# A change to a kernel

A Trainium2 kernel in raw Bass. Each change is traced through the code before it is run; then its result is given, and at the end why.

## The inputs

From the reference program:

~~~python
D_MODEL = 1024
BATCH = 1
SEQ = 1024
DEPTH = 1
ML_H = 4
ML_HD = D_MODEL // 8
ML_W = ML_H * ML_HD
ML_CONV = 4
ML_CHUNK = 64
ATT_H = 8
ATT_KV = 2
ATT_HD = 64
ATT_W = ATT_H * ATT_HD
WINDOW = 128
ATT_BLOCK = WINDOW
ROPE_THETA = 10000.0
MIX_W = ML_W + ATT_W
IN_COLS = 4 * ML_W + 2 * ML_H + ATT_W + 2 * ATT_KV * ATT_HD
D_FF = 2816
FFN_CONV = 3
N_MOD = 6
RMS_EPS = 1e-6
HEAD_DIM = 64
N_Q_HEADS = 8
N_KV_HEADS = 2
Q_PER_KV = N_Q_HEADS // N_KV_HEADS
ATTN_WIDTH = N_Q_HEADS * HEAD_DIM
KV_WIDTH = N_KV_HEADS * HEAD_DIM
ROPE_PAIRS = HEAD_DIM // 4
Q_BLOCK = 128
POOL_WINDOWS = (2, 4, 8, 16)
N_POOL_GROUPS = len(POOL_WINDOWS)
POOL_WIDTH = D_MODEL - ATTN_WIDTH
POOL_GROUP_DIM = POOL_WIDTH // N_POOL_GROUPS
MIX_WIDTH = ATTN_WIDTH + POOL_WIDTH
IN_WIDTH = ATTN_WIDTH + 2 * KV_WIDTH + POOL_WIDTH
D_FF_2 = ((8 * D_MODEL // 3 + 255) // 256) * 256
GRID_W = 64
EPS = 1e-6
_drawn_inputs = setup_inputs
def setup_inputs(seed=0):
    out = dict(first_inputs(seed))
    for name, value in second_inputs(seed + 1).items():
        if name != "x":
            out[name + "_2"] = value
    return out
def setup_inputs(seed=0):
    import zlib
    import numpy as np
    out = dict(_drawn_inputs(seed))
    spreads = {}
    factors = {'pre_mix_g': 3.751,
     'ml_conv_b': 8.0,
     'ml_i_b': 200.0,
     'ml_norm_g': 7.46,
     'attn_sinks': 8.0,
     'attn_norm_g': 4.042,
     'post_mix_g': 3.787,
     'pre_ffn_g': 2.773,
     'ffn_conv_b': 6.994,
     'post_ffn_g': 3.962,
     'norm1_g_2': 2.774,
     'q_norm_g_2': 8.0,
     'k_norm_g_2': 8.0,
     'pool_b_2': 6.442,
     'pool_scale_2': 3.127,
     'norm2_g_2': 7.709}
    for name, (base, spread) in spreads.items():
        noise = np.random.default_rng([zlib.crc32(name.encode()), seed]).standard_normal(out[name].shape)
        drawn = base * np.exp(spread * noise) if base else spread * noise
        out[name] = __import__('jax').numpy.asarray(drawn.astype(out[name].dtype))
    for name, factor in factors.items():
        out[name] = (out[name] * factor).astype(out[name].dtype)
    return out
~~~

## The kernel

This version passes the check below. Parts that the changes do not touch are left out, as marked.

~~~python
import math
from contextlib import ExitStack
import concourse.bass as bass
from concourse import mybir
F32 = mybir.dt.float32
F32R = mybir.dt.float32r
ALU = mybir.AluOpType
ACT = mybir.ActivationFunctionType
AX = mybir.AxisListType
P = 128
D = 1024
T = 1024
DK = D // P
NB = T // P
HALF = 512
FF = 2816
FT = FF // P
# ... lines 18 to 54 left out
    def half(self, mul=1, add=0):
        return At(self.off // 2, self.i, self.per // 2).val(mul, add)
# ... lines 57 to 79 left out
def block_kernel(nc, a, out):
    ctx = ExitStack()
    with ctx:
# ... lines 83 to 120 left out
        with nc.sbuf_tensor("chunk_work", [P, DK * T], F32) as chunk_work:
            pass
        hhi = sb("hhi", [P, DK, T], F32R)
        with nc.sbuf_tensor("lead_work", [P, DK * T], F32) as lead_work:
            pass
        hlo = sb("hlo", [P, DK, T], F32R)
# ... lines 127 to 226 left out
        def half(h):
            return slice(h * HALF, (h + 1) * HALF)
        def product_by_tiles(pe, acc, w, between, passed=None):
            s = w.off % RING
            pe.wait_ge(lo_done, w.val(add=1 + RAW))
            for k in range(DK):
# ... lines 233 to 242 left out
                elif passed:
# ... lines 244 to 321 left out
        class Norm:
# ... lines 323 to 338 left out
            def act_rstd(self, act, r):
                nc.scalar.activation(self.rstd[r], self.sums[r], ACT.Ln, bias=eps, scale=1.0 / D).then_inc(self.log_done, 1)
                act.wait_ge(self.log_done, r + 1)
                nc.scalar.activation(self.rstd[r], self.rstd[r], ACT.Exp, scale=-0.5).then_inc(self.rstd_done, 1)
            def act(self, act):
                last = self.rounds - 1
                if last == 1:
                    self.act_rstd(act, 0)
# ... lines 347 to 406 left out
        with nc.Block("setup") as block:
# ... lines 408 to 498 left out
            def _(act):
# ... lines 500 to 527 left out
                norm_mix.act_rstd(act, 0)
# ... lines 529 to 558 left out
        class HalfNorm:
            def __init__(self, name, src, gain, shift, full, y=None, y_gain=None, x_in=None, x_back=None,
# ... lines 561 to 567 left out
                self.added = [sem(f"{name}_squares_added{r}") for r in range(self.rounds)]
# ... lines 569 to 598 left out
            def square(self, act, r, k, h, src):
                tok = self.columns(r, k, h)
                if r == 1:
                    act.wait_ge(self.x_sum, h * DK + k + 1)
                if k >= 3 and not (r == 0 and k == DK - 1):
                    act.wait_ge(self.added[r], self.n_added(r, k - 2, h))
                nc.scalar.activation(cbuf[:, self.slot(r, k), tok], src[:, tok], ACT.Square).then_inc(self.squared[r], 1)
            def x_squares(self, act, h, ks):
                for k in ks:
                    self.square(act, 1, k, h, self.src[:, k, :])
            def add_squares(self, pool, r, h, ks):
                for k in ks:
# ... lines 611 to 613 left out
                    if k > 1:
                        pool.wait_ge(self.added[r], self.n_added(r, k - 1, h))
                    nc.gpsimd.tensor_tensor(total, total, cbuf[:, self.slot(r, k), tok], ALU.add).then_inc(self.added[r], 1)
            def pe_sums(self, pe, r, h):
                first = self.n_total(r)
                pe.wait_ge(self.added[r], self.n_added(r, first - 1, h))
# ... lines 620 to 627 left out
            def act_rstd(self, act, r, h):
                act.wait_ge(self.summed[r], h + 1)
                root = self.rstd(r, h)
                nc.scalar.activation(root, self.sums(r, h), ACT.Ln, bias=eps, scale=1.0 / D).then_inc(self.log_done, 1)
                self.logs += 1
                act.wait_ge(self.log_done, self.logs)
                nc.scalar.activation(root, root, ACT.Exp, scale=-0.5).then_inc(self.rstd_done[r], 1)
            def dve_y(self, dve, h, ks):
                tok, n0 = half(h), h * DK
                for k in ks:
                    if k == 0:
                        dve.wait_ge(self.rstd_done[0], h + 1)
                    if k < DK:
                        if k >= 2:
                            dve.wait_ge(self.x_sum, n0 + k - 1)
                        nc.vector.scalar_tensor_tensor(out=self.scaled_y[h][k % 2], in0=self.y[:, k, tok],
                                                       scalar=self.y_gain(k), in1=self.rstd(0, h), op0=ALU.mult,
                                                       op1=ALU.mult).then_inc(self.y_scaled, 1)
                    if k == 1 and h == 0:
                        dve.wait_ge(self.x_back, 16 * self.back_parts)
                    if k >= 1:
                        dve.wait_ge(self.y_scaled, n0 + k)
                        nc.vector.tensor_tensor(self.src[:, k - 1, tok], self.x_in[:, k - 1, tok],
                                                self.scaled_y[h][(k - 1) % 2], ALU.add).then_inc(self.x_sum, 1)
# ... lines 652 to 782 left out
        def in_sp(sp):
# ... lines 784 to 786 left out
            for t in range(4, N_IN + 4):
# ... lines 788 to 799 left out
                if t == N_IN - 1:
                    sp.wait_ge(rows_stored, 16)
                    sp.wait_ge(late_reduced, 6 - ADA_FIRST)
                    for c in range(0, NB, 2):
                        two = slice(c * P, (c + 2) * P)
                        sp.dma_start(row_bc[:, :, two], rows_dram[:, two].partition_broadcast(P))\
# ... lines 806 to 850 left out
        def in_act(act):
# ... lines 852 to 856 left out
            for t in range(N_IN):
# ... lines 858 to 880 left out
                elif kind == "conv":
                    if t < 10:
                        act.wait_ge(spilled[t % 4], 48 if t >= 8 else 32)
                    elif t < 12:
# ... lines 885 to 890 left out
                elif kind == "v":
# ... lines 892 to 916 left out
        def in_dve(dve):
# ... lines 918 to 964 left out
            for t in range(N_IN):
# ... lines 966 to 990 left out
                for m in late_at(t):
# ... lines 992 to 995 left out
                    elif seg >= 2:
# ... lines 997 to 1305 left out
        def attention(name, full, stage, ka, va, mix=None, following=None):
# ... lines 1307 to 1427 left out
            with nc.Block(name) as block:
# ... lines 1429 to 1492 left out
                def _(act):
# ... lines 1494 to 1511 left out
                    def body(n, more):
                        for e in range(per_n):
# ... lines 1514 to 1529 left out
                            elif gr is not None:
# ... lines 1531 to 1534 left out
                        elif not more:
# ... lines 1536 to 1774 left out
        class Mix:
            def __init__(self):
                self.squared, self.added, self.summed, self.log_done, self.rstd_done = (
# ... lines 1778 to 1794 left out
            def pool_add(self, pool, pair, h=0):
                total = self.square_of(h, 2 * pair)
                pool.wait_ge(self.squared, 4 * h + 2 * pair + 2)
                nc.gpsimd.tensor_tensor(total, total, self.square_of(h, 2 * pair + 1), ALU.add).then_inc(self.added, 1)
# ... lines 1799 to 1801 left out
            def pe_sum(self, pe, h):
                for pair in range(2):
                    pe.wait_ge(self.added, 2 * h + pair + 1)
# ... lines 1805 to 1910 left out
        class OutFirst(OutProjection):
            def take(self, act, t, h, acc):
                tok = slice(0, T) if t < 4 else half(h)
                self.norm.square(act, 0, t, h, acc)
                return nc.scalar.activation(y1[:, t, tok], acc[:, tok], ACT.Copy)
            def act(self, act):
# ... lines 1917 to 1933 left out
                norm.act_rstd(act, 0, 0)
                norm.x_squares(act, 0, range(0, 1))
                second(0)
                split(0)
                norm.x_squares(act, 0, range(1, 4))
                second(1)
                split(1)
                norm.x_squares(act, 0, range(4, DK))
                second(2)
                split(2)
                norm.act_rstd(act, 1, 0)
# ... lines 1945 to 1949 left out
                norm.act_rstd(act, 0, 1)
                norm.act_operands(act, 0, range(7, DK))
                norm.x_squares(act, 1, range(DK))
                norm.act_rstd(act, 1, 1)
                norm.act_operands(act, 1, range(DK))
            def dve(self, dve):
# ... lines 1956 to 1961 left out
                norm.dve_y(dve, 0, range(0, 4))
                split(0)
                norm.dve_y(dve, 0, range(4, 8))
                split(1)
                norm.dve_y(dve, 0, range(8, DK + 1))
# ... lines 1967 to 1970 left out
                norm.dve_y(dve, 1, range(DK + 1))
# ... lines 1972 to 1986 left out
        class SplitFeedForward:
            PAIRS = FT
            Q = FT // 2
# ... lines 1990 to 2001 left out
            COL1 = 1
            def __init__(self, name, base, y, lead, norm, gate_w, val_w, v0, down_w, finish):
                self.base, self.y, self.lead, self.norm, self.finish = base, y, lead, norm, finish
                self.gate_w, self.val_w, self.v0, self.down_w = gate_w, val_w, v0, down_w
                self.F = {x: sem(f"{name}_{x}") for x in (
                    "raw0", "raw1", "wsum", "whi", "wlo", "tsum", "thi", "tlo", "mm", "gate", "first", "copied", "summed", "hsum",
                    "stored", "tstored", "dload0", "dload1", "dsum", "dstored", "usum", "mixed", "unit0", "unit1", "unit2", "unit3", "hi", "lo", "mm2",
                    "taken", "added", "xadd", "x_in0", "x_in1", "x_in2", "x_in3")}
                self.hid_blocks = nc.dram_tensor(name + "_blocks", (7, self.Q, P, HALF), F32, kind="Internal").ap()
                self.down_sums = nc.dram_tensor(name + "_sums", (self.Q, P, HALF), F32, kind="Internal").ap()
                over_hi, over_lo = (v[:, :].rearrange("p (k t) -> p k t", t=T) for v in (chunk_work, lead_work))
                self.th, self.tl, self.x_in = sum_hi, sum_lo, over_hi
                self.sums = [ar(64, HALF), ar(66, HALF), ar(68, HALF), shared[:, 2048:2560]]
                self.hid = [over_hi[:, 2 * i:2 * i + 2, half(1)] for i in range(2)]
                at = ((base + 3) % RING) * D + HALF
                self.tb = [over_lo[:, i, half(1)] for i in range(3)] + [row_lo[:, at:at + HALF]]
                self.second = [over_lo[:, 4 + i, half(0)] for i in range(4)]
                self.rows3 = [[over_lo[:, i, half(0)] for i in range(3)],
                              [over_lo[:, 3, half(0)], over_lo[:, 3, half(1)], row_hi[:, at:at + HALF]]]
# ... lines 2021 to 2045 left out
            def summed(self, eng, n, what):
                at = {"u2": 0 if n else 1, "u4": 2, "c22": 3, "c21": 4, "product0": 5, "c12": 6,
                      "product1": 7 if n == self.PAIRS - 3 else 8}[what]
                eng.wait_ge(self.F["summed"], 7 * n + at)
            def added(self, eng, i, n):
                eng.wait_ge(self.F["added"], 4 * {1: 0, 3: 1, 4: 2, 5: 3, 6: 4}[i] + n + 1)
# ... lines 2052 to 2063 left out
            def m_free(self, eng, u):
                if u < 8:
                    eng.wait_ge(self.F["mm"], 7 * (self.PAIRS - 3) + (2, 3, 5, 6)[u // 2])
                else:
                    eng.wait_ge(self.F["mm2"], self.multiplied2(u - 8))
            def w_free(self, eng, u):
                if u < 7:
                    eng.wait_ge(self.F["mm"], 7 * (self.PAIRS - 3) + u + 1)
# ... lines 2072 to 2080 left out
            def row(self, n, col):
                return self.y[:, n, half(self.COL1 if col == 1 else 1 - self.COL1)]
# ... lines 2083 to 2089 left out
            def store_hidden(self, sp, q):
                F = self.F
                if q == 0:
                    sp.wait_ge(F["first"], 2)
                else:
                    self.summed(sp, 2 * q - 1, "product1")
                he, ho = self.hid
                one, two = self.COL1, 1 - self.COL1
                for i, v in ((0, he[:, one, :]), (1, ho[:, one, :]), (2, ho[:, two, :])):
                    sp.dma_start(self.hid_blocks[i, q], v).then_inc(F["stored"], 16)
            def store_hidden_sums(self, sp, q):
                F = self.F
                sp.wait_ge(F["hsum"], 4 * q + 4)
                for i, v in enumerate(self.tb):
                    sp.dma_start(self.hid_blocks[3 + i, q], v).then_inc(F["tstored"], 16)
# ... lines 2105 to 2119 left out
            def load_unit(self, sp, u):
# ... lines 2121 to 2129 left out
                sp.dma_start(shared[:, s * HALF:(s + 1) * HALF], self.hid_blocks[block, q]).then_inc(F["unit" + str(s)], 16)
            def sp(self, sp):
# ... lines 2132 to 2137 left out
                for j in range(2, self.PAIRS):
                    if j + 2 < self.PAIRS:
# ... lines 2140 to 2142 left out
                    if j % 2 == 0:
                        self.store_hidden(sp, j // 2 - 1)
                        self.store_hidden_sums(sp, j // 2 - 1)
                sp.wait_ge(F["wlo"], 7 * (self.PAIRS - 2))
                sp.wait_ge(F["stored"], 48 * (self.Q - 1))
                for u in range(self.UNITS):
                    if u == 9:
                        self.store_hidden(sp, self.Q - 1)
                    elif u == self.Q - 1:
                        sp.wait_ge(F["stored"], 48 * self.Q)
                    elif u == self.Q + 1:
                        self.store_hidden_sums(sp, self.Q - 1)
                    elif u == 2 * self.Q:
# ... lines 2156 to 2158 left out
                    if turn == 0 and 0 <= q < self.Q:
                        if q == 0:
                            sp.wait_ge(F["mm"], 7 * (self.PAIRS - 3) + 1)
# ... lines 2162 to 2164 left out
                    if u in self.X_UNITS:
                        if u == self.X_UNITS[0]:
                            sp.wait_ge(F["mm"], 7 * (self.PAIRS - 2))
# ... lines 2168 to 2175 left out
            def pe_pair(self, pe, j):
                F, n = self.F, j - 2
                for e in range(7):
# ... lines 2179 to 2185 left out
                    elif e == 1 and n >= 2:
                        self.summed(pe, n - 2, "u4")
                    elif e == 2:
# ... lines 2189 to 2192 left out
                    elif e == 3:
                        self.copied(pe, n, "c1")
                    elif e == 4:
                        self.summed(pe, n, "u2")
                    elif e == 5:
                        self.copied(pe, n, "c7")
                    elif e == 6 and n >= 2:
# ... lines 2200 to 2211 left out
            def pe_unit(self, pe, u):
# ... lines 2213 to 2215 left out
                if q == 0 and i in (0, 2):
                    self.c11_out(pe, self.PAIRS - 4 + i // 2)
                    self.summed(pe, self.PAIRS - 4 + i // 2, "c12")
                fresh = q == 0 and i != 1
                for n in range(4):
                    if q == 0:
                        if i in (1, 4):
                            pe.wait_ge(F["taken"], n + (1 if i == 1 else 5))
                        elif i > 2:
                            self.added(pe, {3: 1, 5: 3, 6: 4}[i], n)
# ... lines 2226 to 2235 left out
            def pe_last_units(self, pe):
                F, a, b = self.F, self.UNITS - 2, self.UNITS - 1
                pe.wait_ge(F["lo"], 2 * b + 2)
                for n in range(4):
                    if n == 3 and self.finish:
                        self.added(pe, 6, 0)
# ... lines 2242 to 2244 left out
            def pe(self, pe):
# ... lines 2246 to 2248 left out
                for j in range(2, self.PAIRS):
                    self.pe_pair(pe, j)
                self.pe_units(pe)
            def pe_units(self, pe):
                for u in range(self.UNITS - 2):
                    self.pe_unit(pe, u)
                    b = u - 6 * self.Q - 4
                    if b == 0:
                        self.added(pe, 5, 3)
# ... lines 2258 to 2260 left out
                    elif b == NB // 2:
                        self.finish.pe_right(pe)
                self.pe_last_units(pe)
                for n in range(1, 4):
                    self.added(pe, 6, n)
# ... lines 2266 to 2308 left out
            def act(self, act):
                F, last = self.F, self.PAIRS - 1
# ... lines 2311 to 2324 left out
                for j in range(2, self.PAIRS):
# ... lines 2326 to 2337 left out
                    else:
                        self.summed(act, n - 2, "product1")
# ... lines 2340 to 2363 left out
            def dve_first(self, dve, p):
# ... lines 2365 to 2367 left out
                nc.vector.tensor_tensor(self.hid[p], acc, g, ALU.mult).then_inc(self.F["first"], 1)
            def dve_product(self, dve, j, h):
# ... lines 2370 to 2375 left out
                else:
                    if j % 2 == 0:
                        dve.wait_ge(F["stored"], 48 * (j // 2))
                    self.copied(dve, n, "g2")
                    self.summed(dve, n, "c22")
                nc.vector.tensor_tensor(self.hid[j % 2][:, h, :], self.gate_of(j)[:, half(h)], self.val_of(j)[:, half(h)],
# ... lines 2382 to 2387 left out
                nc.vector.tensor_tensor(g, g, self.bank(j, 3), ALU.add).then_inc(F["summed"], 1)
# ... lines 2389 to 2403 left out
            def dve_ended(self, dve, i):
                F = self.F
                if i in (None, 0, 2):
                    return
                if i == 1:
                    dve.wait_ge(F["x_in0"], 64)
                for n in range(4):
                    dve.wait_ge(F["mm2"], self.ended(i, n))
                    up_n, down_n = self.out_bank(up, n), self.out_bank(down, n)
                    c11, c12, c21, c22 = self.row(n, 1), self.row(n, 0), self.row(4 + n, 1), self.row(4 + n, 0)
                    if i == 1:
                        nc.vector.tensor_tensor(c11, self.x_in[:, n, half(1)], up_n, ALU.add).then_inc(F["added"], 1)
                    elif i == 3:
                        dve.wait_ge(F["taken"], n + 1)
                        nc.vector.tensor_tensor(c12, c12, up_n, ALU.add).then_inc(F["added"], 1)
                    elif i == 4:
                        self.added(dve, 3, n)
                        nc.vector.tensor_tensor(c22, c12, down_n, ALU.add)
                        dve.wait_ge(F["xadd"], n + 1)
                        nc.vector.tensor_tensor(c21, c21, down_n, ALU.add).then_inc(F["added"], 1)
                        self.added(dve, 4, n)
                        nc.vector.tensor_tensor(c21, c21, c12, ALU.add).then_inc(F["mixed"], 1)
                    elif i == 5:
                        nc.vector.tensor_tensor(c12, c12, up_n, ALU.add)
                        dve.wait_ge(F["xadd"], 4 + n + 1)
                        nc.vector.tensor_tensor(c22, c22, up_n, ALU.add).then_inc(F["added"], 1)
                    else:
                        dve.wait_ge(F["xadd"], 8 + n + 1)
                        nc.vector.tensor_tensor(c12, c12, down_n, ALU.add).then_inc(F["added"], 1)
            def dve(self, dve):
                F, last = self.F, self.PAIRS - 1
# ... lines 2435 to 2445 left out
                for j in range(2, self.PAIRS):
# ... lines 2447 to 2459 left out
                    nc.vector.tensor_tensor(v[:, half(0)], g[:, half(1)], self.bank(j, 1), ALU.add).then_inc(F["summed"], 1)
# ... lines 2461 to 2466 left out
                    nc.vector.tensor_tensor(g[:, half(1)], g[:, half(1)], self.bank(j, 1), ALU.add).then_inc(F["summed"], 1)
                    self.summed(dve, n, "u4")
                    self.copied(dve, n, "c7")
                    nc.vector.tensor_tensor(v[:, half(1)], v[:, half(1)], g[:, half(1)], ALU.add).then_inc(F["summed"], 1)
                    ahead(4)
                    dve.wait_ge(F["mm"], 7 * n + 6)
                    nc.vector.tensor_tensor(v[:, half(0)], v[:, half(0)], self.bank(j, 2), ALU.add).then_inc(F["summed"], 1)
# ... lines 2474 to 2478 left out
                for u in range(7, self.UNITS):
                    self.dve_ended(dve, self.ends_at(u))
                    self.dve_unit_sum(dve, u + 1)
                    self.dve_unit(dve, u)
                self.dve_ended(dve, 6)
# ... lines 2484 to 2507 left out
            def pool_hidden(self, pool, q):
                F, (he, ho) = self.F, self.hid
                if q == 0:
                    pool.wait_ge(F["first"], 2)
                else:
                    self.summed(pool, 2 * q - 1, "product1")
                    pool.wait_ge(F["tstored"], 64 * q)
                t1, t2, t3, t4 = self.tb
                b11, b12, b21, b22 = he[:, self.COL1, :], he[:, 1 - self.COL1, :], ho[:, self.COL1, :], ho[:, 1 - self.COL1, :]
# ... lines 2517 to 2520 left out
            def pool_down(self, pool, q):
                F, (a11, a21, a22) = self.F, self.rows3[q % 2]
                pool.wait_ge(F["dload" + str(q % 2)], 48 * (q // 2 + 1))
                self.pool_link(pool, "dsum", 2 * q + 1, nc.gpsimd.tensor_tensor(a22, a21, a22, ALU.add))
                nc.gpsimd.tensor_tensor(a22, a22, a11, ALU.subtract).then_inc(F["dsum"], 1)
            def pool(self, pool):
# ... lines 2527 to 2531 left out
                for j in range(2, self.PAIRS):
                    if j + 1 < self.PAIRS:
                        self.pool_weights(pool, j + 1)
                    if j % 2 == 0:
                        self.pool_hidden(pool, j // 2 - 1)
                self.pool_down(pool, 0)
                self.pool_hidden(pool, self.Q - 1)
                for q in range(1, self.Q):
                    self.pool_down(pool, q)
                for part, ready in ((1, None), (2, 4), (3, 5)):
                    at, h = self.X_PARTS[part]
                    pool.wait_ge(F["x_in" + str(part)], 64)
                    for n in range(4):
                        if ready:
                            self.added(pool, ready, n)
                        else:
                            pool.wait_ge(F["taken"], 4 + n + 1)
                        r = self.row(at + n, h)
                        nc.gpsimd.tensor_tensor(r, r, self.x_in[:, at + n, half(h)], ALU.add).then_inc(F["xadd"], 1)
        band_park = nc.dram_tensor("band_park", (P, 2, 2 * P), F32, kind="Internal").ap()
        class ConvFeedForward(SplitFeedForward):
            COL1 = 0
            TAIL = ("x_in", "tap0", "step0", "conv0", "tap", "step", "conv", "gelu", "prod", "band")
            def __init__(self, name, *args):
                super().__init__(name, *args)
                self.F.update({x: sem(f"{name}_{x}") for x in self.TAIL})
                at = ((self.base + 3) % RING) * D + HALF
                over_lo = lead_work[:, :].rearrange("p (k t) -> p k t", t=T)
                self.conv_gate = [over_lo[:, 3, half(1)], row_hi[:, at:at + HALF]]
                self.rows3 = [[over_lo[:, i, half(0)] for i in range(3)],
                              [over_lo[:, 3, half(0)], over_lo[:, 4, half(1)], over_lo[:, 5, half(1)]]]
                self.tail = None
            def col(self, nm, j, off=0):
                return par[:, PAR[nm] + off + j:PAR[nm] + off + j + 1]
            def tapped(self, eng, n, what):
                eng.wait_ge(self.F["tap"], 5 * n + {"g0": 1, "edge": 2, "v1": 3, "v0": 4, "g1": 5}[what])
            def convolved(self, eng, n, what):
                eng.wait_ge(self.F["conv"], 4 * n + {"g0": 1, "v1": 2, "v0": 3, "g1": 4}[what])
            def copied(self, eng, n, what):
                eng.wait_ge(self.F["copied"], 2 * n + {"c1": 1, "c7": 2}[what])
            def summed(self, eng, n, what):
                if what == "product1":
                    eng.wait_ge(self.F["prod"], 2 * n + 2)
                else:
                    eng.wait_ge(self.F["summed"], 5 * n + {"u2": 1, "u4": 2, "c22": 3, "c21": 4, "c12": 5}[what])
            def classical_out(self, pe, p, t):
                pe.wait_ge(self.F["conv0"], 2 * p + t + 1)
            def c11_out(self, pe, n):
                self.convolved(pe, n, "g0")
            def classical(self, p, t):
                return quad[2 * p + t][:, :], (self.val_of if t else self.gate_of)(p)
# ... lines 2583 to 2588 stand in the diff
                sp.dma_start(band_park, bandR[:, :, :].bitcast(F32)).then_inc(F["band"], 16)
                sp.wait_ge(F["band"], 16)
                self.load_pair(sp, 2)
                self.norm.park(sp)
                sp.wait_ge(lo_done, self.base + 4 + RAW)
                self.load_pair(sp, 3)
                for j in range(2, self.PAIRS):
                    if j + 2 < self.PAIRS:
                        sp.wait_ge(F["wlo"], 7 * (j - 2) + 6)
                        sp.wait_ge(F["wsum"], 4 * (j - 2) + 4)
                        self.load_pair(sp, j + 2)
                    if j % 2 == 0:
                        self.store_hidden(sp, j // 2 - 1)
                        self.store_hidden_sums(sp, j // 2 - 1)
# ... lines 2603 to 2614 stand in the diff
                    q, turn = divmod(u - 3, 3)
# ... lines 2616 to 2623 stand in the diff
                    if 3 * self.Q < u <= 3 * self.Q + 16:
                        k, h = (u - 3 * self.Q - 1) % 8, (u - 3 * self.Q - 1) // 8
                        sp.dma_start(x_back[:, k, half(h)], x_park[:, k, half(h)]).then_inc(x_back2, 16)
                    if u == 60:
                        for t in range(2):
                            load(sp, At(T_IN2 + t), tile_source(At(T_IN2 + t)))
                for t in range(2, 4):
                    load(sp, At(T_IN2 + t), tile_source(At(T_IN2 + t)))
                sp.wait_ge(F["mm2"], self.ended(6, 3))
                sp.wait_ge(F["lo"], 2 * self.UNITS)
                sp.dma_start(bandR[:, :, :].bitcast(F32), band_park).then_inc(F["band"], 16)
                self.tail.park(sp)
# ... lines 2636 to 2642 stand in the diff
                self.tail.pe_sums(pe, 1, 0)
            def act_taps(self, act, p):
                act.wait_ge(self.norm.scaled, 2 * DK)
                for t in range(2):
                    multiplied(act, At(self.base + 2 * p + t))
                    src, c = self.classical(p, t)
                    nc.scalar.activation(c, src, ACT.Identity, scale=self.col("ffn_conv_w2", p, FT * t),
                                         bias=self.col("ffn_conv_b", p, FT * t)).then_inc(self.F["tap0"], 1)
            def act_first_gelu(self, act, p):
                act.wait_ge(self.F["conv0"], 2 * p + 1)
                c = self.gate_of(p)
                nc.scalar.activation(c, c, ACT.Gelu_apprx_tanh).then_inc(self.F["gate"], 1)
            def act_tap(self, act, j, what, src):
                off = FT if what[0] == "v" else 0
                nc.scalar.activation(self.conv_out(j, what), src, ACT.Identity, scale=self.col("ffn_conv_w2", j, off),
                                     bias=self.col("ffn_conv_b", j, off)).then_inc(self.F["tap"], 1)
            def act_gelu(self, act, j, h):
                self.convolved(act, j - 2, "g" + str(h))
                c = self.conv_gate[h]
                nc.scalar.activation(c, c, ACT.Gelu_apprx_tanh).then_inc(self.F["gelu"], 1)
            def act(self, act):
                F, last = self.F, self.PAIRS - 1
                self.lead.act(act)
# ... lines 2666 to 2680 left out
                for j in range(2, self.PAIRS):
# ... lines 2682 to 2701 left out
                    act.wait_ge(F["mm"], 7 * n + 3)
                    nc.scalar.activation(self.val_of(j)[:, half(1)], self.bank(j, 2), ACT.Copy).then_inc(F["copied"], 1)
                    ahead(2)
                    if n:
                        self.act_gelu(act, j - 1, 1)
                    act.wait_ge(F["mm"], 7 * n + 4)
                    if n:
                        act.wait_ge(F["prod"], 2 * (n - 1) + 1)
                    self.act_tap(act, j, "g0", self.bank(j, 0))
                    nc.scalar.activation(self.gate_of(j)[:, HALF - 2:HALF], self.bank(j, 0)[:, HALF - 2:HALF], ACT.Copy)\
                      .then_inc(F["tap"], 1)
                    ahead(3)
                    self.act_gelu(act, j, 0)
                    for e in range(4, 7):
                        ahead(e)
                    act.wait_ge(F["hsum"], 4 * (j // 2))
                    act.wait_ge(F["stored"], 48 * (j // 2))
                    self.summed(act, n, "c22")
                    self.act_tap(act, j, "v1", self.val_of(j)[:, half(1)])
                    self.summed(act, n, "c21")
                    self.act_tap(act, j, "v0", self.val_of(j)[:, half(0)])
                self.summed(act, last - 2, "c12")
                act.wait_ge(F["prod"], 2 * (last - 3) + 2)
# ... lines 2725 to 2745 stand in the diff
                tail.act_rstd(act, 1, 0)
                tail.act_operands(act, 0, range(0, 4))
                for k in range(4, DK):
                    tail.square(act, 0, k, 1, self.y[:, k, :])
                tail.act_operands(act, 0, range(4, DK))
                tail.act_rstd(act, 0, 1)
                self.act_split(act, 2)
                tail.x_squares(act, 1, range(2))
                self.act_split(act, 3)
                tail.x_squares(act, 1, range(2, DK))
                tail.act_rstd(act, 1, 1)
                tail.act_operands(act, 1, range(DK))
            def act_split(self, act, t):
                act.wait_ge(self.F["mm2"], self.multiplied2(self.UNITS - 7 + 2 * t + 1) if t < 2 else self.ended(6, 3))
                split_hi(act, At(T_IN2 + t))
            def dve_taps(self, dve, p, t):
                F, i = self.F, 2 * p + t
                src, c = self.classical(p, t)
                dve.wait_ge(F["tap0"], i + 1)
                nc.vector.scalar_tensor_tensor(out=c[:, 1:T], in0=src[:, 0:T - 1], scalar=self.col("ffn_conv_w01", p, (2 + t) * FT),
                                               in1=c[:, 1:T], op0=ALU.mult, op1=ALU.add).then_inc(F["step0"], 1)
                dve.wait_ge(F["step0"], i + 1)
                nc.vector.scalar_tensor_tensor(out=c[:, 2:T], in0=src[:, 0:T - 2], scalar=self.col("ffn_conv_w01", p, t * FT),
                                               in1=c[:, 2:T], op0=ALU.mult, op1=ALU.add).then_inc(F["conv0"], 1)
            def dve_first(self, dve, p):
# ... lines 2771 to 2774 left out
                nc.vector.tensor_tensor(self.hid[p], v, g, ALU.mult).then_inc(self.F["first"], 1)
# ... lines 2776 to 2803 left out
                nc.vector.tensor_tensor(g, g, self.bank(j, 3), ALU.add).then_inc(F["summed"], 1)
                self.dve_conv(dve, j, "v1", self.val_of(j))
            def dve(self, dve):
                F, last = self.F, self.PAIRS - 1
# ... lines 2808 to 2822 left out
                for j in range(2, self.PAIRS):
# ... lines 2824 to 2832 left out
                        self.dve_tail_block(dve, j - 1)
                    ahead(0)
                    dve.wait_ge(F["mm"], 7 * n + 2)
                    self.copied(dve, n, "c1")
                    nc.vector.tensor_tensor(v[:, half(0)], g[:, half(1)], self.bank(j, 1), ALU.add).then_inc(F["summed"], 1)
                    if n:
                        self.dve_conv(dve, j - 1, "v0", self.val_of(j - 1))
                    ahead(1)
                    if n:
                        self.dve_conv(dve, j - 1, "g1", self.gate_of(j - 1))
                    ahead(2)
                    ahead(3)
                    self.dve_conv(dve, j, "g0", self.bank(j, 0))
                    dve.wait_ge(F["mm"], 7 * n + 5)
                    nc.vector.tensor_tensor(g[:, half(1)], g[:, half(1)], self.bank(j, 1), ALU.add).then_inc(F["summed"], 1)
                    self.summed(dve, n, "u4")
                    self.copied(dve, n, "c7")
                    nc.vector.tensor_tensor(v[:, half(1)], v[:, half(1)], g[:, half(1)], ALU.add).then_inc(F["summed"], 1)
                    ahead(4)
                    dve.wait_ge(F["mm"], 7 * n + 6)
                    nc.vector.tensor_tensor(v[:, half(0)], v[:, half(0)], self.bank(j, 2), ALU.add).then_inc(F["summed"], 1)
                    ahead(5)
                    ahead(6)
# ... lines 2856 to 2871 stand in the diff
                tail.dve_y(dve, 1, range(3, 6))
                split_lo(dve, At(T_IN2 + 3))
                tail.dve_y(dve, 1, range(6, DK + 1))
                tail.dve_operands(dve, 1, range(DK + 1))
            def dve_ended(self, dve, i):
                F = self.F
                if i in (None, 0, 2):
                    return
                for n in range(4):
                    dve.wait_ge(F["mm2"], self.ended(i, n))
                    up_n, down_n = self.out_bank(up, n), self.out_bank(down, n)
                    c11, c12, c21, c22 = self.row(n, 1), self.row(n, 0), self.row(4 + n, 1), self.row(4 + n, 0)
                    if i == 1:
                        nc.vector.tensor_copy(c11, up_n).then_inc(F["added"], 1)
                    elif i == 3:
                        dve.wait_ge(F["taken"], n + 1)
                        nc.vector.tensor_tensor(c12, c12, up_n, ALU.add).then_inc(F["added"], 1)
                    elif i == 4:
                        self.added(dve, 3, n)
                        nc.vector.tensor_tensor(c22, c12, down_n, ALU.add)
                        dve.wait_ge(F["taken"], 4 + n + 1)
                        nc.vector.tensor_tensor(c21, c21, down_n, ALU.add).then_inc(F["added"], 1)
                        self.added(dve, 4, n)
                        nc.vector.tensor_tensor(c21, c21, c12, ALU.add).then_inc(F["mixed"], 1)
                    elif i == 5:
                        nc.vector.tensor_tensor(c12, c12, up_n, ALU.add)
                        nc.vector.tensor_tensor(c22, c22, up_n, ALU.add).then_inc(F["added"], 1)
                    else:
                        self.added(dve, 5, n)
                        nc.vector.tensor_tensor(c12, c12, down_n, ALU.add).then_inc(F["added"], 1)
            def pool_products(self, pool, j):
                F, n = self.F, j - 2
                for h in range(2):
                    pool.wait_ge(F["gelu"], 2 * n + h + 1)
                    self.convolved(pool, n, "v" + str(h))
                    o = self.hid[j % 2][:, h, :]
                    nc.gpsimd.tensor_tensor(o, o, self.conv_gate[h], ALU.mult).then_inc(F["prod"], 1)
            def pool(self, pool):
                F, tail = self.F, self.tail
                self.lead.pool(pool)
                self.pool_weights(pool, 2)
                for k in range(4):
                    self.pool_operands(pool, k)
                for j in range(2, self.PAIRS):
                    if j + 1 < self.PAIRS:
                        self.pool_weights(pool, j + 1)
                    if j > 2:
# ... lines 2919 to 2928 stand in the diff
                tail.add_squares(pool, 0, 1, range(1, 7))
                tail.add_squares(pool, 1, 1, range(1, 6))
        x_back = hhi[:, :, :].bitcast(F32)
        x_back2 = sem("x_back2")
        norm1_2 = HalfNorm("norm1_2", xt, lambda k: par_col("norm1_g_2", k), None, 0, y=xt, y_gain=lambda k: coef_col(3, k),
                           x_in=x_back, x_back=x_back2,
                           scaled_y=[[b[i][:, half(1)] for i in range(2)] for b in (up, down)], back_parts=16)
        ffn1 = ConvFeedForward("ffn1", T_FF, xt, w_out, norm_ffn, a["w_up"], a["w_up"], FF, a["w_down"], None)
        ffn1.tail = norm1_2
        pool_u = ar(0, 4, T)
        PADT = T + 16
        edges = sb("pool_edges", [P, 64])
        pool_base = 48 * 256
        padded = [arena[:, pool_base + PADT * i:pool_base + PADT * (i + 1)] for i in range(5)]
        pool_wt = gateF[:, :, :].rearrange("p a b -> p (a b)").rearrange("p (g d) -> p g d", g=4)
        ends = small[:, 0:16]
        edge_t = edges[:, :]
        class Pooling:
            def __init__(self):
                self.loaded, self.given, self.step, self.mean = (
                    sem("pool_" + x) for x in ("in", "given", "steps", "means"))
                self.product_done, self.biased, self.steps = sem("pool_out"), sem("pool_bias"), 0
            def sp(self, sp):
# ... lines 2952 to 2962 left out
            def sums(self, pool, g, n):
                one, two = padded[4], padded[g]
# ... lines 2965 to 2967 left out
                cur, nxt, span = padded[g], one, PADT
                for lv in range(g + 1):
# ... lines 2970 to 2972 left out
                    cur, nxt = nxt, (two if nxt is one else one)
# ... lines 2974 to 3000 left out
            def product(self, pe, g):
                if g == 0:
                    pe.wait_ge(self.mean, 4)
                elif g == 1:
# ... lines 3005 to 3019 left out
        tables, squared, summed, logs, roots, normed, turned, stepped, q_hi, q_lo, passed = (
            sem("rope2_" + x) for x in ("tables", "squares", "sums", "logs", "rstd", "normed", "rotated", "steps",
                                        "hi", "lo", "passed"))
# ... lines 3023 to 3275 left out
        class OutSecond(OutProjection):
            def act(self, act):
# ... lines 3278 to 3280 left out
                def squares(t, h):
                    if t < 4:
                        act.wait_ge(up_free, self.u0 + t + 3)
                    elif h == 0:
# ... lines 3285 to 3287 left out
                    norm.square(act, 0, t, h, xt[:, t, :])
# ... lines 3289 to 3298 left out
                norm.act_rstd(act, 0, 0)
# ... lines 3300 to 3310 left out
                norm.act_rstd(act, 0, 1)
# ... lines 3312 to 3362 left out
        class Output:
            EARLY, LATE = range(NB // 2, NB), range(NB // 2)
            def __init__(self):
                self.turned, self.copied, self.stored = sem("out_turned"), sem("out_copied"), sem("out_stored")
# ... lines 3367 to 3370 left out
            def last_bank(self, odd):
                return down[0][:, half(odd)][:, 0:256].rearrange("p (a c) -> p a c", a=2)
            def last_rows(self, odd):
                return rows[:, odd:NB // 2:2, 384:512]
# ... lines 3375 to 3419 left out
            def sp(self, sp):
                for i, b in enumerate(self.EARLY):
                    sp.wait_ge(self.copied, i + 1)
                    sp.dma_start(out_v[b], rows[:, b, :]).then_inc(self.stored, 16)
                for i, b in enumerate(self.LATE):
                    sp.wait_ge(self.right_copied, i + 1)
                    sp.dma_start(out_v[b][:, half(1)], rows[:, b, half(1)]).then_inc(self.stored, 16)
                for i, b in enumerate(self.LATE):
                    sp.wait_ge(self.dve_left if i % 2 else self.act_left, 3)
                    sp.dma_start(out_v[b][:, half(0)], rows[:, b, half(0)]).then_inc(self.stored, 16)
                sp.wait_ge(self.stored, 16 * (NB + NB // 2))
# ... lines 3431 to 3436 left out
def position_tables():
# ... lines 3438 to 3442 left out
    one = _np.tile(ang1, (4, 1))
# ... lines 3444 to 3446 left out
    two = _np.tile(_np.concatenate([row, row, col, col]), (2, 1))
    rope = _np.stack([_np.cos(one), _np.sin(one), _np.cos(two), _np.sin(two)], axis=1).astype(f)
# ... lines 3449 to 3468 left out
~~~

## The check

Each version is built for the chip and then run in the instruction-level simulator with its race detector on. The run must end, and the outputs must be finite and agree with the reference within bounds. A version can fail by a data race, a semaphore race, a deadlock, NaN or inf, wrong values, a read of memory that it has not written, or a refusal by the build. The simulator fills memory that was never written with NaN and refuses most reads of bytes that still belong to an earlier tile.

## Change 1, to the kernel above

~~~diff
--- before.py
+++ after.py
@@ -2583,6 +2583,12 @@
             def conv_out(self, j, what):
                 t, h = what[0] == "v", int(what[1])
                 return self.hid[j % 2][:, h, :] if t else self.conv_gate[h]
+            def store_last_hidden(self, sp, odd):
+                q, (he, ho) = self.Q - 1, self.hid
+                self.summed(sp, 2 * q - 2 + odd, "product1")
+                one, two = self.COL1, 1 - self.COL1
+                for i, v in (((1, ho[:, one, :]), (2, ho[:, two, :])) if odd else ((0, he[:, one, :]),)):
+                    sp.dma_start(self.hid_blocks[i, q], v).then_inc(self.F["stored"], 16)
             def sp(self, sp):
                 F = self.F
                 self.lead.sp(sp)
@@ -2603,12 +2609,16 @@
                 sp.wait_ge(F["wlo"], 7 * (self.PAIRS - 2))
                 sp.wait_ge(F["stored"], 48 * (self.Q - 1))
                 for u in range(self.UNITS):
-                    if u == 9:
-                        self.store_hidden(sp, self.Q - 1)
+                    if u == 7:
+                        self.store_last_hidden(sp, 0)
                     elif u == self.Q - 1:
+                        sp.wait_ge(F["stored"], 48 * (self.Q - 1) + 16)
+                    elif u == 15:
+                        self.store_last_hidden(sp, 1)
+                    elif u == 18:
+                        self.store_hidden_sums(sp, self.Q - 1)
+                    elif u == 2 * self.Q - 1:
                         sp.wait_ge(F["stored"], 48 * self.Q)
-                    elif u == self.Q + 1:
-                        self.store_hidden_sums(sp, self.Q - 1)
                     elif u == 2 * self.Q:
                         sp.wait_ge(F["tstored"], 64 * self.Q)
                     self.load_unit(sp, u)
@@ -2616,8 +2626,6 @@
                     if turn == 0 and 0 <= q < self.Q:
                         if q == 0:
                             sp.wait_ge(F["mm"], 7 * (self.PAIRS - 3) + 1)
-                        elif q == 1:
-                            sp.wait_ge(F["mm"], 7 * (self.PAIRS - 2))
                         self.load_down_rows(sp, q)
                     if turn == 0 and 0 < q <= self.Q:
                         self.store_down_sums(sp, q - 1)
@@ -2636,7 +2644,7 @@
             def pe_units(self, pe):
                 for u in range(self.UNITS - 2):
                     self.pe_unit(pe, u)
-                    if u == 6 * self.Q + 4:
+                    if u == 6 * self.Q + 2:
                         self.added(pe, 5, 3)
                         self.tail.pe_sums(pe, 0, 0)
                 self.pe_last_units(pe)
@@ -2725,21 +2733,22 @@
                 self.act_tap(act, last, "g1", self.gate_of(last)[:, half(1)])
                 self.act_gelu(act, last, 1)
                 nc.scalar.preload_act_table_set(LN_EXP)
+                tail = self.tail
                 for u in range(7, self.UNITS):
                     self.act_ended(act, self.ends_at(u))
                     self.act_unit(act, u)
-                tail = self.tail
-                for k in range(DK):
-                    if k < 4:
-                        self.added(act, 1, k)
-                    else:
-                        act.wait_ge(F["mixed"], k - 3)
-                    tail.square(act, 0, k, 0, self.y[:, k, :])
-                tail.act_rstd(act, 0, 0)
+                    if 58 <= u < 58 + DK:
+                        k = u - 58
+                        if k < 4:
+                            self.added(act, 1, k)
+                        else:
+                            act.wait_ge(F["mixed"], k - 3)
+                        tail.square(act, 0, k, 0, self.y[:, k, :])
+                    elif u == 73:
+                        tail.act_rstd(act, 0, 0)
                 self.act_split(act, 0)
-                tail.x_squares(act, 0, range(4))
+                tail.x_squares(act, 0, range(DK))
                 self.act_split(act, 1)
-                tail.x_squares(act, 0, range(4, DK))
                 for k in range(4):
                     self.added(act, 6, k)
                     tail.square(act, 0, k, 1, self.y[:, k, :])
@@ -2856,16 +2865,17 @@
                 self.dve_tail_block(dve, last)
                 self.dve_conv(dve, last, "v0", self.val_of(last))
                 self.dve_conv(dve, last, "g1", self.gate_of(last))
+                tail = self.tail
                 for u in range(7, self.UNITS):
                     self.dve_ended(dve, self.ends_at(u))
                     self.dve_unit_sum(dve, u + 1)
                     self.dve_unit(dve, u)
-                tail = self.tail
+                    if u >= 74:
+                        tail.dve_y(dve, 0, (u - 74,))
+                tail.dve_y(dve, 0, range(3, DK + 1))
+                self.dve_ended(dve, 6)
                 split_lo(dve, At(T_IN2))
-                tail.dve_y(dve, 0, range(0, 6))
                 split_lo(dve, At(T_IN2 + 1))
-                tail.dve_y(dve, 0, range(6, DK + 1))
-                self.dve_ended(dve, 6)
                 tail.dve_operands(dve, 0, range(DK + 1))
                 tail.dve_y(dve, 1, range(0, 3))
                 split_lo(dve, At(T_IN2 + 2))
@@ -2919,10 +2929,12 @@
                         self.pool_products(pool, j - 1)
                     if j % 2 == 0:
                         self.pool_hidden(pool, j // 2 - 1)
+                self.pool_down(pool, 0)
+                self.pool_down(pool, 1)
                 self.pool_products(pool, self.PAIRS - 1)
-                self.pool_down(pool, 0)
+                self.pool_down(pool, 2)
                 self.pool_hidden(pool, self.Q - 1)
-                for q in range(1, self.Q):
+                for q in range(3, self.Q):
                     self.pool_down(pool, q)
                 tail.add_squares(pool, 0, 0, range(1, 7))
                 tail.add_squares(pool, 1, 0, range(1, 6))
~~~

### Trace

1. The diff, hunk by hunk.
 - New `store_last_hidden(sp, odd)`: DRAM `hid_blocks[0..2, 10]` from `self.hid`, semaphore `stored`.
 - SP unit loop: last hidden stores move from u = 9 to u = 7 and u = 15, the sums store from 12 to 18; `stored` is awaited at u = 10 and u = 21.
 - SP: `sp.wait_ge(F["mm"], 7 * (self.PAIRS - 2))` for q == 1 goes. It stands before `self.load_down_rows(sp, q)`, which fills `rows3[1]`.
 - PE: `tail.pe_sums(pe, 0, 0)` moves from u = 70 to u = 68.
 - ACT: tail squares move to u = 58..65, `act_rstd(act, 0, 0)` to u = 73, all half-0 `x_squares` before `act_split(1)`.
 - DVE: `dve_y` for k = 0..2 moves to u >= 74, the rest before `dve_ended(6)` and both `split_lo` calls.
 - Pool: `pool_down` 0 and 1 precede the last `pool_products`; 2 precedes `pool_hidden(10)`.

2. Constants: FT = 22, so PAIRS = 22, Q = 11, last pair j = 21, n = 19. `6 * self.Q + 4` is 70; the use of seven blocks of 11 fits UNITS = 77.

3. Are the split stores aimed at finished data? q = 10. For odd = 0, `summed(18, "product1")` is `prod >= 38`, j = 20, which is `hid[0]`, `he`. For odd = 1, `prod >= 40`, j = 21, `ho`. Slots match. `stored` has been waited to 480; one DMA takes it to 496 (awaited at u = 10), and two more to 528 (awaited at u = 21). Each threshold is the full sum of everything issued so far, so no partial fill satisfies it. This closes.

4. Can SP stall at u = 7? `prod` 38 comes from `pool_products(20)` in Pool's j = 21 trip, before `pool_down(0)`. Pool then waits `dload0`, `dload1` at 48, issued by SP at u = 3 and u = 6, both before u = 7's wait. Pool's `dload0` for q = 2 comes from u = 9; at u = 7 SP needs 38 only, which is already produced by then. The wait for 40 is at u = 15, after Pool's rows. No printed cycle here.

5. What did the removed wait protect? In `ConvFeedForward`, `rows3[1]` is `[over_lo[:, 3, half(0)], over_lo[:, 4, half(1)], over_lo[:, 5, half(1)]]`. `over_lo` is a view of `lead_work`, whose space is released just before `hlo = sb("hlo", [P, DK, T], F32R)` and has the same size. So these bytes appear to be rows 3, 4 and 5 of the low part of the lead norm's result, which the pair products take as operand. Which product reads rows 4 and 5, half 1, last?

6. The seven products can be read off their outputs.
 - `v[half(0)] = g[half(1)] + bank(j, 1)` after mm 7n+2: u2, the first product plus e = 1.
 - `val_of(j)[half(1)]` copies bank 2 after mm 7n+3: c7, e = 2.
 - `act_tap(act, j, "g0", self.bank(j, 0))` after mm 7n+4: c11, with e = 3 accumulated on e = 0.
 - `g[half(1)] + bank(j, 1)` after mm 7n+5: u4; adding c7 gives c22.
 - `v[half(0)] + bank(j, 2)` after mm 7n+6: c21.
 - `g + bank(j, 3)`: c12 = u4 plus e = 6.
This is Winograd's scheme: e = 0 is A11·B11, e = 3 is A12·B21, e = 6 is (a sum of A blocks)·B22, and e = 1, 2, 4, 5 use sums of B. `m_free` agrees: the summed operands are released at counts 2, 3, 5, 6, exactly e = 1, 2, 4, 5.

7. Which bytes are B22? B12 is never used raw, and `hid` at `over_hi[:, 0:4, half(1)]`, `tb` at `over_lo[:, 0:3, half(1)]` and `conv_gate[0]` at `over_lo[:, 3, half(1)]` are overwritten during the pairs. So B12 is rows 0..3, half 1. B11 is rows 0..3, half 0; `rows3[0]`, inside it, is loaded after mm `7 * 19 + 1`, just after e = 0. That leaves B22 as rows 4..7, half 1. Two of the three destinations of `rows3[1]` lie in B22's low part, read by e = 6 of pair 21. Its completion is mm = 140, exactly the wait that was deleted.

8. Does another wait supply mm 140 before u = 6? SP passes `wlo >= 140` and `stored >= 480` before the loop; `wlo` counts weight splits, which precede the product using them. At u = 3 it waits mm >= 134. The prod wait of 38 is only at u = 7, after u = 6's `load_down_rows(1)`, and concerns pair 20. In the u = 6 trip `load_unit(sp, 6)` comes first; its waits are left out. It refills slot 2 of four if slots cycle, so it naturally needs unit 2 consumed. `w_free` gives mm >= 136 for u = 2, and `m_free(2)` gives 136. Neither reaches 140.

9. Could `load_down_rows` itself hold the wait? Its body is left out. It is shared with the base class, whose `rows3[1]` avoids rows 4 and 5. The base loop has `if q == 0:` with the 134 wait and then only three hidden lines, room for the load and the store of sums. So the q == 1 wait was apparently particular to the override, and guarded this reuse. Other hidden lines could still supply an order, which lowers the certainty somewhat.

10. Consequence: SP's DMA into `over_lo[:, 4, half(1)]` and `over_lo[:, 5, half(1)]` has no order after the PE reads of the same bytes in e = 6 of pair 21. The Trainium skill's architecture page says engines run in parallel and synchronise only through semaphores, so issue position on SP orders nothing against PE.

11. Pool's early `pool_down(1)` adds a second writer: `nc.gpsimd.tensor_tensor(a22, a21, a22, ALU.add)` writes `over_lo[:, 5, half(1)]` after `dload1 >= 48`. It formerly followed `pool_products(21)`, whose v1 convolution depends on c22 at mm 139 only, so even the old order leaned on the SP wait for e = 6.

12. The tail moves, briefly. `scaled_y[0]` lies in `up`; DVE's last read of `up` is `dve_ended(5)`, and product 6 ends into `down`. `dve_y` at u = 74 waits `rstd_done[0]`, from ACT at u = 73, from PE's sums after unit 68. `x_back` is issued at u = 34..49. ACT's `x_squares(act, 0, range(DK))` needs `x_sum` up to 8, which DVE produces before `split_lo`. No printed cycle. `ends_at` is left out, so the `mixed` waits at u = 62..65 cannot be placed exactly against DVE.

13. Weighing: the hidden-store split closes by count, and the tail moves show no printed fault. The removed q == 1 wait leaves DMA writes into the low B22 rows unordered with the last product of pair 21. The race detector should report that pair of accesses first; wrong values would be secondary. The forecast is a data race.

Verdict before the run: it fails with a data race (chance of passing: 17 in 100).

### Result

The version failed with a data race.

~~~text
RaceCondition: Single-core race (core 0)
WRITE(lead_work) without proper synchronization with prior op READ(hlo) which is PE instruction #4150, but this WRITE is only synchronized with PE instructions through #4136. The current op is SDMA packets on HWDGE queue of SP (qSPDynamicHW) engines 0,1,2,3,4,5,6,7,8,9,10,11,12,13,14,15 (#258 on engine 0).
Prior Instruction I-13174 :  PE Matmult out=[dt.float32@ps3_set+512:[[1024, 128], [1, 512]]] in=[dt.float32r@hlo_set+4608:[[8192, 128], [1, 512]], dt.float32r@whi_set+1024:[[4096, 128], [1, 128]]] start_tensor_calc=False stop_tensor_calc=False tile_size=(128, 128) tile_position=(0, 0) 
Current Instruction I-5962 :  SP DMACopy out=[dt.float32@lead_work_set+4608:[[8192, 128], [1, 512]]] in=[dt.float32@in_w_down_set+262656:[[1024, 128], [1, 512]]] queue=qSPDynamicHW mode=Copy oob_is_err=True cce_op=AluOpType.bypass single_packet=False ant_dge_precooked=True  update:S[late_ada_loaded5]+=16
~~~

## Trying a fix

Steps 7 and 10 found it: `lead_work` offset 4608 is row 4, column 512, the DMA destination `over_lo[:, 4, half(1)]`; the reader is PE #4150, against order through #4136. The deleted `q == 1` wait must precede that load again; it covers row 5 as well.

~~~diff
--- before.py
+++ after.py
@@ -2627,4 +2627,6 @@
                         if q == 0:
                             sp.wait_ge(F["mm"], 7 * (self.PAIRS - 3) + 1)
+                        elif q == 1:
+                            sp.wait_ge(F["mm"], 7 * (self.PAIRS - 2))
                         self.load_down_rows(sp, q)
                     if turn == 0 and 0 < q <= self.Q:
~~~

Count 140 completes the last product of pair 21, so both the DMA and Pool's later write come after its reads. The new risk is a cycle: `pool_down(1)` now precedes `pool_products(21)`. Printed waits in pair 21 need `prod` only to 37, which `pool_products(20)` supplies, so none shows. The moved tail work could still hide a second fault behind left-out lines. Chance of passing: 80 in 100.

The patched version passed the check.

The pass confirms that restoring the 140 wait closes the reported race and that the order causes no deadlock in this run; the patched version was not run on a chip. This cures the fault. It gives up the change's freedom to issue the second down-row load before count 140; the rest stays. "need `prod` only to 37" is false: `act.wait_ge(F["prod"], 2 * (last - 3) + 2)`, before pair 21's `g1` tap, needs 38, which `pool_products(20)` also supplies.

## Why change 1 failed

A DMA may reuse an aliased operand's bytes only when it is ordered after the last product that reads them, for instance by a wait on that product's count or on work that itself waited for it. The rule comes from the code's aliasing and counts. Before the change, `sp.wait_ge(F["mm"], 7 * (self.PAIRS - 2))` gave that order. On a chip the product could read the new bytes too (not run): the Trainium skill says engines synchronise only through semaphores.

The trace in hindsight. The forecast was right; steps 5 to 8 decided it. Step 11 is false: "depends on c22 at mm 139 only, so even the old order leaned on the SP wait". c22 follows u4, at 7 × 19 + 5 = 138; 139 gates c21. `pool_products` also waits for both gelus, and the second follows `self.summed(last - 2, "c12")`, which on step 6's own reading includes e = 6. By that reading the old Pool order alone kept Pool's write after e = 6; the wait before the c12 sum stands in a left-out line.

Steps 8 and 9 left open whether hidden lines in `load_unit` or `load_down_rows` supplied the order; the message shows that they did not. Step 6's product order was inferred. In the patched version the second writer of step 11 is ordered too, because `dload1` comes from a DMA issued after the 140 wait.

To carry over. When a change deletes a wait before a DMA into a buffer aliasing a matmul operand, find the last product reading those exact rows and halves, and check that a remaining wait, directly or through another engine, passes only after that product.
